# A change to a kernel

A Trainium2 kernel in raw Bass. Each change is traced through the code before it is run; then its result is given, and at the end why.

## The inputs

From the reference program:

~~~python
D_MODEL = 1024
BATCH = 1
SEQ = 256
DEPTH = 2
CHUNK = 64
Q_BLOCK = 128
P_DIM = 256
MLA_HEADS = 8
MLA_NOPE = 64
MLA_ROPE = 32
MLA_V = 64
Q_LORA = 256
KV_LORA = 256
ROPE_BASE = 10000.0
SB_HEADS = 8
SB_DIM = 64
FOX_HEADS = 16
FOX_DIM = 64
D_FF = ((-(-8 * D_MODEL // 3)) + 255) // 256 * 256
DEEPNORM_ALPHA = (2.0 * DEPTH) ** 0.25
DEEPNORM_BETA = (8.0 * DEPTH) ** -0.25
N_EVEN = (DEPTH + 1) // 2
N_ODD = DEPTH // 2
IN_A = Q_LORA + KV_LORA + MLA_ROPE
IN_B = 3 * SB_HEADS * SB_DIM
IN_C = 3 * FOX_HEADS * FOX_DIM + FOX_HEADS
MIX_A = MLA_HEADS * MLA_V + SB_HEADS * SB_DIM
MIX_C = FOX_HEADS * FOX_DIM
DEPTH_2 = 1
D_MIX = D_MODEL
RET_HEADS = 4
RET_DK = 128
RET_DV = 128
RET_CHUNK = 128
NSA_HEADS = 8
NSA_KV_GROUPS = 2
NSA_HPG = NSA_HEADS // NSA_KV_GROUPS
NSA_DH = 64
CMP_LEN = 32
CMP_STRIDE = 16
CMP_HID = 256
SEL_BLOCK = 64
SEL_TOPN = 16
WINDOW = 512
FORCED_SCORE = 1e9
ROPE_THETA = 10000.0
PEER_HEADS = 8
PEER_NKEYS = 128
PEER_TOPK = 16
PEER_DQ = 256
def setup_inputs(seed=0):
    out = dict(first_inputs(seed))
    for name, value in second_inputs(seed + 1).items():
        if name != "x":
            out[name + "_2"] = value
    return out
def setup_inputs(seed=0):
    import zlib
    import numpy as np
    out = dict(_drawn_inputs(seed))
    spreads = {}
    factors = {'a_q_norm': 8.0,
     'a_kv_norm': 8.0,
     'ple_b_gate': 8.0,
     'b_ada_2': 3.448,
     'g_norm_mix_2': 8.0,
     'pe_cmp_k_2': 8.0,
     'pe_cmp_v_2': 8.0,
     'w_cmp_k1_2': 3.569,
     'b_cmp_k1_2': 8.0,
     'w_cmp_k2_2': 3.546,
     'b_cmp_v1_2': 40.966,
     'g_norm_ffn_2': 7.647,
     'g_norm_final_2': 7.789}
    for name, (base, spread) in spreads.items():
        noise = np.random.default_rng([zlib.crc32(name.encode()), seed]).standard_normal(out[name].shape)
        drawn = base * np.exp(spread * noise) if base else spread * noise
        out[name] = __import__('jax').numpy.asarray(drawn.astype(out[name].dtype))
    for name, factor in factors.items():
        out[name] = (out[name] * factor).astype(out[name].dtype)
    return out
~~~

## The kernel

This version passes the check below. Parts that the changes do not touch are left out, as marked.

~~~python
from contextlib import ExitStack
import numpy as np
import concourse.bass as bass
from concourse import mybir
F32 = mybir.dt.float32
F32R = mybir.dt.float32r
U32 = mybir.dt.uint32
ALU = mybir.AluOpType
ACT = mybir.ActivationFunctionType
AX = mybir.AxisListType
ENG = mybir.EngineType
P = 128
S = 256
NT = S // P
D = 1024
KD = D // P
# ... lines 17 to 76 left out
def build(nc, a, out):
# ... lines 78 to 80 left out
    T, C, V, G = pe.e, act.e, dve.e, pool.e
# ... lines 82 to 94 left out
    banks = base.enter_context(nc.psum_tensor("bank", [P, 8 * HALF], F32))
    bank = [banks[:, i * HALF:(i + 1) * HALF] for i in range(8)]
# ... lines 97 to 99 left out
    xs = sb(base, "xs", [P, KD, 2, S], F32R)
    xh, xl = xs[:, :, 0, :], xs[:, :, 1, :]
# ... lines 102 to 137 left out
    def split(q, i=None, low=V):
# ... lines 139 to 144 left out
    def step(products, low=V, hold=False, meantime=None):
# ... lines 146 to 167 left out
    def mm3(o, left, right, start, stop):
        T.matmul(o, left[0], right[0], start=start, stop=False, skip_group_check=True)
        T.matmul(o, left[0], right[1], start=False, stop=False, skip_group_check=True)
        return T.matmul(o, left[1], right[0], start=False, stop=stop, skip_group_check=True)
# ... lines 172 to 178 left out
    def two_k(dst, j, nk, left, need, hold=False, by_token=False, meantime=None):
        def products(h, l):
            ks = (2 * j, 2 * j + 1)
            for a_, b_ in ((0, 0), (0, 1), (1, 0), (1, 1)):
                t, kk = (a_, b_) if by_token else (b_, a_)
                need(ks[kk])
                k, ts, cs = ks[kk], slice(t * P, (t + 1) * P), slice(kk * HALF, (kk + 1) * HALF)
# ... lines 186 to 189 left out
        return step(products, hold=hold, meantime=meantime)
# ... lines 191 to 234 left out
    def keep_running(b, n):
        for _ in range(n):
            T.matmul(b[:, 0:P], ident, iota, start=True, stop=True, skip_group_check=True)
# ... lines 238 to 353 left out
    def rope(dst, src, cos, sin, h, d, scope_tiles, ready, free=None):
        ta, tb = scope_tiles
        hd = d // 2
        cb = cos.unsqueeze(1).broadcast_to([P, h, d])
        s1 = sin[:, 0:hd].unsqueeze(1).broadcast_to([P, h, hd])
        s2 = sin[:, hd:d].unsqueeze(1).broadcast_to([P, h, hd])
# ... lines 360 to 367 left out
    def values(o_banks, col, dv, w, v):
        T.matmul(o_banks[0][:, col:col + dv], w[:, 0:P], v[0], start=True, stop=True, skip_group_check=True)
        T.matmul(o_banks[1][:, col:col + dv], w[:, P:2 * P], v[0], start=True, stop=False, skip_group_check=True)
        return T.matmul(o_banks[1][:, col:col + dv], w[:, 2 * P:3 * P], v[1], start=False, stop=True,
                        skip_group_check=True)
# ... lines 373 to 381 left out
    def values_T(o, w, v, first=True, last=True):
        T.matmul(o, v[0], w[:, 0:S], start=first, stop=False, skip_group_check=True)
        return T.matmul(o[:, P:S], v[1], w[:, S:384], start=False, stop=last, skip_group_check=True)
# ... lines 385 to 394 left out
    def softmax_stream(units, mask, scale, scores, turns, outs, taken, give, masked, fill, opened=None, closing=None,
# ... lines 396 to 419 left out
        for st in range(len(units) + 3):
            u = st
            if u < len(units):
# ... lines 423 to 425 left out
                T.matmul(b[:, 0:P], q[:, 0:P], k[:, 0:P], start=True, stop=True, skip_group_check=True)
                scored = pe.did(T.matmul(b[:, P:3 * P], q[:, P:2 * P], k, start=True, stop=True,
                                         skip_group_check=True))
# ... lines 429 to 526 left out
    for _ in range(11):
        idle = T.matmul(bank[7][:, 0:S], z[:, 0, 0:P], z[:, 0, 0:S], start=True, stop=True, skip_group_check=True)
# ... lines 529 to 547 left out
    def mixer_a():
# ... lines 549 to 588 left out
        def sb_scores(h, b, stop):
            T.matmul(b[:, 0:S], skT[:, h // 2, 0:P], sqT[:, h, :], start=True, stop=stop, skip_group_check=True)
            return pe.did(T.matmul(b[:, S:384], skT[:, h // 2, P:S], sqT[:, h, P:S], start=False, stop=stop,
                                   skip_group_check=True))
# ... lines 593 to 613 left out
        for t in range(NT):
            normed.append(dve.did(V.tensor_tensor(
                cn[:, t, :].rearrange("p (c n) -> p c n", c=2), bank[t][:, :].rearrange("p (c n) -> p c n", c=2),
                sr[:, 2 * t:2 * t + 2].unsqueeze(2).broadcast_to([P, 2, 256]), ALU.mult)))
# ... lines 618 to 649 left out
        for t in range(NT):
            kc = pool.did(G.tensor_copy(ka[:, t, :, NOPE:QKD], kr_t[:, t:t + 1, :].broadcast_to([P, NH, ROPE])))
        later["c"] = load_behind(8, ada["silu_c"][:, :], a["c"].broadcast_to([P, D]), "c")
# ... lines 653 to 705 left out
        later["rows"] = load_behind(pos["q"], rows[:, :, :], a["rows0"].unsqueeze(0).broadcast_to([P, 5, D]), "rows0")
# ... lines 707 to 719 left out
        def sb_sums(h):
            b = zb[h % 2]
            T.wait_ge(*spz[h])
            T.matmul(b[:, 0:384], cst("suffix"), lz[:, h, :], start=False, stop=False, skip_group_check=True)
            cum[h] = pe.did(T.matmul(b[:, P:S], ones, lz[:, h, S:384], start=False, stop=True, skip_group_check=True))
# ... lines 725 to 821 left out
        C.wait_ge(*zf)
        ab = act.did(C.activation(fa[:, :], fz[:, :], ACT.Abs))
        C.wait_ge(*ab)
        ex = act.did(C.activation(fe[:, :], fa[:, :], ACT.Exp, scale=-1.0))
        v_piece(0, 0, 6)
        C.wait_ge(*ex)
        ln = act.did(C.activation(fe[:, :], fe[:, :], ACT.Ln, bias=1.0))
        v_piece(0, 1, 6)
        V.wait_ge(*ln)
        lf = dve.did(V.scalar_tensor_tensor(fz[:, :], fz[:, :], 0.0, fe[:, :], ALU.min, ALU.subtract))
        V.wait_ge(*lf)
        cu = dve.did(V.tensor_tensor_scan(fcum[:, :], fone[:, :], fz[:, :], 0.0, ALU.mult, ALU.add))
        V.wait_ge(*cu)
        cum = dve.did(V.tensor_scalar(fcum[:, :], fcum[:, :], -float(DH ** 0.5), None, ALU.mult))
        G.wait_ge(*cum)
        ld_cum = load(G, kT[DH:DH + 1, :, :], fcum[:, :], "fox_cum")
        head_piece("q", 0, 7)
        head_piece("k", 0, 6)
        head_piece("q", 1, 7)
        def fill(st):
            if st % 4 and st < 17:
                ada_now()
            if st == 0:
                head_piece("k", 1, 6)
            elif st == 1:
                head_piece("q", 2, 7)
            elif st == 2:
                head_piece("k", 2, 6)
                v_piece(1, 0, 7)
            elif st == 3:
                v_piece(1, 1, 7)
            elif st == 4:
                head_piece("q", 3, 6)
                head_piece("k", 3, 7)
            elif st == 5:
                head_piece("q", 4, 6)
            elif st == 6:
                head_piece("k", 4, 7)
                v_piece(2, 0, 6)
            elif st == 7:
                v_piece(2, 1, 6)
            elif st == 8:
                head_piece("q", 5, 7)
                head_piece("k", 5, 6)
            elif st == 9:
                head_piece("q", 6, 7)
            elif st == 10:
                head_piece("k", 6, 6)
                v_piece(3, 0, 7)
            elif st == 11:
                v_piece(3, 1, 7)
            elif st == 12:
                head_piece("q", 7, 6)
                head_piece("k", 7, 7)
            elif st < 16:
                out_piece(0, st - 13)
            else:
                out_piece(1, st - 16)
        units = [(h, qT[0:DH + 1, h, :], kT[0:DH + 1, h, :], [value_pair(vv, s, h) for s in range(2)],
                  None, True, True,
                  lambda h=h: (copied["q", h], copied["k", h], qone, vv_zero, ld_cum)) for h in range(FOXH)]
        inner = softmax_stream(units, cst("causal"), DH ** -0.5, bank[0:2], bank[2:4], bank[4:6], split_mix, give,
                               masked, fill, same_step=True)
        out_piece(0, 3)
        for t in range(NT):
            residual_half(z, st, 0, t, mixed[0], bank[6 + t])
        out_piece(1, 3)
        before_norm = issued()
        norm(first_token["done"], mixed[1], bank[0:2])
        for lane in (act, dve, pool):
            lane.wait(*before_norm)
        inner.close()
        scope.close()
    def ffn(st, scope, layer):
        hh = sb(scope, f"h_high{layer}", [P, KF, S], F32R)
        hl = sb(scope, f"h_low{layer}", [P, KF, S], F32R)
        sg = [sb(scope, f"silu{layer}_{i}", [P, S]) for i in range(3)]
        hf = [sb(scope, f"h_full{layer}_{i}", [P, S]) for i in range(3)]
        s_silu = nc.alloc_semaphore(f"silu_done{layer}")
        s_gate = nc.alloc_semaphore(f"gate_steps{layer}")
        q0 = pos["q"]
        def wide(g, k, h, l):
            ks = slice(k * P, (k + 1) * P)
            T.matmul(g[:, :], h[:, ks], xs[:, k, :, :].rearrange("p a t -> p (a t)"), start=k == 0, stop=False,
                     skip_group_check=True)
            return T.matmul(g[:, 0:S], l[:, ks], xh[:, k, :], start=False, stop=k == KD - 1, skip_group_check=True)
        def products_side_by_side():
            T.wait_ge(s_low, q0 + 2)
            for k in range(KD):
                need_x(k)
                for piece in range(2):
                    h, l = wh[(q0 + piece) % AHEAD], wl[(q0 + piece) % AHEAD]
                    last = wide(bank[3 * piece], k, h, l)
                    if k == KD - 1:
                        last.then_inc(s_used, 1)
        def tile(u, i):
            n3 = 0 if i is None else i * 3
            n9 = 0 if i is None else i * 9
            n15 = 0 if i is None else i * 15
            s = 0 if i is None else i * BODY
            q = q0 + 2 * u
            ga, gb = bank[u % 3], bank[3 + u % 3]
            for piece, g in ((0, ga), (1, gb)):
                if piece == 0:
                    if i is not None or u >= 3:
                        T.wait_ge(s_gate, n15 + 5 * (u - 3) + 2)
                def products(h, l, g=g):
                    for k in range(KD):
                        if i is None:
                            need_x(k)
                        last = wide(g, k, h, l)
                    return last
                if u or i is not None:
                    piece_ops(q + piece, s, products)
                elif piece == 0:
                    products_side_by_side()
                split(q + piece + AHEAD, i)
                if piece == 0:
                    C.wait_ge(s_used, s + (q + 1))
                    if i is not None or u >= 3:
                        C.wait_ge(s_gate, n15 + 5 * (u - 3) + 3)
                    C.activation(sg[u % 3][:, :], ga[:, S:2 * S], ACT.Copy).then_inc(s_silu, 1)
                    V.wait_ge(s_silu, n9 + (3 * u + 1))
                    V.tensor_tensor(sg[u % 3][:, :], ga[:, 0:S], sg[u % 3][:, :], ALU.add).then_inc(s_gate, 1)
            C.wait_ge(s_gate, n15 + (5 * u + 1))
            C.activation(sg[u % 3][:, :], sg[u % 3][:, :], ACT.Silu).then_inc(s_silu, 1)
            C.wait_ge(s_used, s + (q + 2))
            if i is not None or u >= 3:
                C.wait_ge(s_gate, n15 + 5 * (u - 3) + 5)
            C.activation(hf[u % 3][:, :], gb[:, S:2 * S], ACT.Copy).then_inc(s_silu, 1)
            V.wait_ge(s_silu, n9 + (3 * u + 3))
            V.tensor_tensor(hf[u % 3][:, :], gb[:, 0:S], hf[u % 3][:, :], ALU.add).then_inc(s_gate, 1)
            V.wait_ge(s_gate, n15 + (5 * u + 2))
            V.tensor_tensor(hf[u % 3][:, :], sg[u % 3][:, :], hf[u % 3][:, :], ALU.mult).then_inc(s_gate, 1)
            V.wait_ge(s_gate, n15 + (5 * u + 3))
            row = u if i is None else bass.ds(n3 + u, 1)
            hrow = hh[:, row, :] if i is None else hh[:, row, :].rearrange("p a t -> p (a t)")
            lrow = hl[:, row, :] if i is None else hl[:, row, :].rearrange("p a t -> p (a t)")
            V.tensor_copy(hrow, hf[u % 3][:, :]).then_inc(s_gate, 1)
            V.wait_ge(s_gate, n15 + (5 * u + 4))
            V.tensor_tensor(lrow, hf[u % 3][:, :], hrow, ALU.subtract).then_inc(s_gate, 1)
        pf = sb(scope, f"p_f{layer}", [P, 2, S])
        phh = sb(scope, f"p_h{layer}", [P, 2, S], F32R)
        pll = sb(scope, f"p_l{layer}", [P, 2, S], F32R)
        pool.wait((dve.sem, dve.n), (act.sem, act.n), (pe.sem, pe.n))
        ld_p = load(G, pf[:, :, :], a["p_fm"][layer], f"p{layer}")
        for u in range(9):
            tile(u, None)
            if u == 0 and layer == 0:
                act.wait(later["c"])
                ada["cond"] = act.did(C.activation(ada["silu_c"][:, :], ada["silu_c"][:, :], ACT.Silu))
                ada["next"] = 0
            if u < 4:
                xd = x_block(u % 2, u // 2, 0)
            elif u == 4:
                C.wait_ge(*ld_p)
                h = act.did(C.activation(phh[:, :, :], pf[:, :, :], ACT.Copy))
                V.wait_ge(*h)
                p_ready = dve.did(V.tensor_tensor(pll[:, :, :], pf[:, :, :], phh[:, :, :], ALU.subtract))
            else:
                ada_now()
        if layer == 0:
            later["rows01"] = load_rows(0, 2, xd)
        else:
            later["rows23"] = load_rows(2, 4, (s_used, q0 + 20))
            later["rows4"] = load_rows(4, 5, (s_used, q0 + 32))
        with nc.Fori(3, KF // 3, engines=(ENG.PE, ENG.Activation, ENG.DVE)) as i:
            for u in range(3):
                tile(u, i)
# ... lines 991 to 1017 left out
        def gated(g, t, y, between=None):
# ... lines 1019 to 1102 left out
    def load_rows(lo, hi, read):
        G.wait_ge(*read)
        return load(G, rows[:, lo:hi, :], a["rows1"][lo:hi].unsqueeze(0).broadcast_to([P, hi - lo, D]), f"rows1_{lo}")
# ... lines 1106 to 1192 left out
    kdup = {n: sb(inner, f"kdup_{n}", [P, NT, 2, 2, DH]) for n in ("kc", "vc", "ks", "kw")}
# ... lines 1194 to 1200 left out
    kTz = {n: sb(inner, f"kT_{n}", [P, 2, 2, S]) for n in ("ks", "kw")}
# ... lines 1202 to 1232 left out
    for n in ("ks", "kw"):
# ... lines 1234 to 1251 left out
        return step(products, hold=by_token, meantime=meantime)
    def both(b):
# ... lines 1254 to 1257 left out
    def rope_quarter(n, b, h, d, kind, y):
# ... lines 1259 to 1261 left out
        cos = cst(f"cos_{kind}").rearrange("p (t d) -> p t d", t=NT).unsqueeze(2)
        sin = cst(f"sin_{kind}").rearrange("p (t d) -> p t d", t=NT).unsqueeze(2)
        V.wait_ge(*y)
        dve.wait(added.get("last"))
        V.tensor_tensor(ta, src, cos.broadcast_to([P, NT, h, d]), ALU.mult)
        V.tensor_tensor(tb[:, :, :, 0:hd], src[:, :, :, hd:d], sin[:, :, :, 0:hd].broadcast_to([P, NT, h, hd]), ALU.mult)
        read[n] = dve.did(V.tensor_tensor(tb[:, :, :, hd:d], src[:, :, :, 0:hd],
                                          sin[:, :, :, hd:d].broadcast_to([P, NT, h, hd]), ALU.mult))
# ... lines 1270 to 1274 left out
        added[n] = added["last"] = pool.did(G.tensor_tensor(rot[r][:, :, :].rearrange("p t c -> p (t c)"), rtab[0][:, :],
                                                            rtab[1][:, :], ALU.add))
# ... lines 1277 to 1317 left out
    def doubled(n, ta, tb, i):
        for t in range(NT):
            k_ = pool.did(G.tensor_tensor(kdup[n][:, t, :, :, :],
                                          ta[:, t, 2 * i:2 * i + 2, :].unsqueeze(2).broadcast_to([P, 2, 2, DH]),
                                          tb[:, t, 2 * i:2 * i + 2, :].unsqueeze(2).broadcast_to([P, 2, 2, DH]), ALU.add))
        added[n] = added["last"] = k_
    def windows_sum(n, pe_name, free=None):
        V.wait_ge(*turned_in[n])
        dve.wait(free)
        for g in range(2):
            sv_ = shifted[n][:, g, :].rearrange("p (c w) -> p w c", w=16)
            for half in range(2):
                added["sum", n] = dve.did(V.tensor_tensor(
                    win[:, 8 * half:8 * half + 8, g, :], sv_[:, 0:16:2, half:half + NCB],
                    vcol(pe_name, 8 * half, 8).unsqueeze(2).broadcast_to([P, 8, NCB]), ALU.add))
# ... lines 1333 to 1339 left out
    y = both(bank[1])
    dg1 = diagonals(row_diag, 2 * KD)
    rotated_quarter("nq0", bank[1], 4, DH, "n", y, 0)
    y = both(bank[0])
    ga1, ga1_done = row_of(ga1_row, row_diag, dg1)
    rotated_quarter("nq1", bank[0], 4, DH, "n", y, 1)
    y = both(bank[2])
    pair_ab = rope_quarter("kcs", bank[2], 4, DH, "n", y)
    doubled("kc", *pair_ab, 0)
    doubled("ks", *pair_ab, 1)
    turn_quarter("nq0", 0, bank[1], nqT[:, 0:2, :], read["nq0"])
    y = both(bank[3])
    C.wait_ge(*y)
    for t in range(NT):
        vdup = act.did(C.activation(kdup["vc"][:, t, :, :, :],
                                    bank[3][:, t * QC:t * QC + P].rearrange("p (g d) -> p g d", g=2).unsqueeze(2)
                                    .broadcast_to([P, 2, 2, DH]), ACT.Copy))
    vs_in = act.did(C.activation(nvs[:, :, :, DH:P], by_token(bank[3])[:, :, P:QC].rearrange("p t (g d) -> p t g d", g=2), ACT.Copy))
    turn_quarter("nq1", 1, bank[0], nqT[:, 2:4, :], read["nq1"])
    y = both(bank[4])
# ... lines 1360 to 1371 left out
    quarter(bank[6], (xh, xl), 0, need_x, meantime=lambda y: windows_low("vc"))
    turn_key_apart("ks", bank[0], added["ks"], turned_in["nq1"])
# ... lines 1374 to 1378 left out
        last = T.transpose(bank[5][:, S + t * 32:S + t * 32 + 3 * NH], gt_f[:, t * P:(t + 1) * P], ident[0:3 * NH, 0:3 * NH])
# ... lines 1380 to 1409 left out
    def cmp_hidden(n, bias, b):
# ... lines 1411 to 1416 left out
        for m in range(2):
# ... lines 1418 to 1420 left out
            else:
                for g in range(2):
                    last = act.did(C.activation(hidv[:, m, g, :, 0:NCB], src[:, g, :].unsqueeze(1).broadcast_to([P, 4, NCB]),
                                                ACT.Gelu_apprx_tanh, bias=vcol(bias, m)))
        cmp_in["hid", n] = last
    def cmp_values(b):
        pe.wait(cmp_in["hid", "vc"], ld_cmp2)
        for g in range(2):
            for m in range(2):
                v_ = T.matmul(b[:, 384 + g * DH:384 + (g + 1) * DH], hidv[:, m, g, :, :].rearrange("p a c -> p (a c)"),
                              cmp2[:, m, P:P + DH], start=(m == 0), stop=(m == 1), skip_group_check=True)
# ... lines 1432 to 1449 left out
    def cmp_scores(b):
        pe.wait(cmp_in["k"])
        for t in range(NT):
            for m in range(NH // 2):
                last = T.matmul(b[:, t * S + m * 2 * NCB:t * S + (m + 1) * 2 * NCB], nqT[:, m, t * P:(t + 1) * P],
                                kc_pair[:, m // 2, :, :].rearrange("p a c -> p (a c)"), start=True, stop=True,
                                skip_group_check=True)
        s_ = pe.did(last)
        V.wait_ge(*s_)
        for t in range(NT):
            d_ = dve.did(V.scalar_tensor_tensor(
                sc_[:, t, :, :], b[:, t * S:t * S + NH * NCB].rearrange("p (h c) -> p h c", h=NH), DH ** -0.5,
                cst("cmp_add", t * NCB, NCB).unsqueeze(1).broadcast_to([P, NH, NCB]), ALU.mult, ALU.add))
# ... lines 1463 to 1466 left out
        for t in range(NT):
            d_ = dve.did(V.tensor_tensor(sc_[:, t, :, :], sc_[:, t, :, :], cmx[:, t, :].unsqueeze(2).broadcast_to([P, NH, NCB]),
# ... lines 1469 to 1471 left out
    def cmp_weights():
        V.wait_ge(*cmp_in["exp"])
        dve.wait(z1)
        for t in range(NT):
            d_ = dve.did(V.tensor_tensor(pc_[:, t, :, 0:NCB], sc_[:, t, :, :],
                                         cst("cmp_01", t * NCB, NCB).unsqueeze(1).broadcast_to([P, NH, NCB]), ALU.mult))
# ... lines 1478 to 1486 left out
        for t in range(NT):
            cmp_in["weights"] = dve.did(V.tensor_tensor(pc_[:, t, :, :], pc_[:, t, :, :],
                                                        csm[:, t, :].unsqueeze(2).broadcast_to([P, NH, 32]), ALU.mult))
# ... lines 1490 to 1498 left out
    def opened(g):
        pe.wait(zr)
        T.matmul(bank[4][:, :], zrow[:, :], xs[0:1, 0, :, :].rearrange("p a t -> p (a t)"), start=True, stop=False,
                 skip_group_check=True)
    def closing(g):
        pe.wait(cmp_in["turned"], cmp_in["v"])
        for pair_ in range(2):
            last = T.matmul(bank[4][:, pair_ * S:(pair_ + 1) * S], vblk[:, g, 2 * pair_:2 * pair_ + 2, :].rearrange("p h d -> p (h d)"),
                            pcT[:, g, :], start=False, stop=pair_ == 1, skip_group_check=True)
        return pe.did(last)
    def ret_scores(h, b, free):
        pe.wait(turned_in["rq0"], turned_in["rq1"], turned_in["rk0"], turned_in["rk1"] if h >= 2 else None, free)
        T.matmul(b[:, 0:S], rkT[:, h, 0:P], rqT[:, h, :], start=True, stop=True, skip_group_check=True)
        decayed["scores", h] = pe.did(T.matmul(b[:, S:384], rkT[:, h, P:S], rqT[:, h, P:S], start=True, stop=True,
                                               skip_group_check=True))
# ... lines 1514 to 1662 left out
    for h in range(NH):
        own = slice(0, P) if h % 2 else slice(DH, 3 * DH)
        for branch, kn, vt in ((1, "ks", nvs), (2, "kw", nvw)):
# ... lines 1666 to 1678 left out
    def residual_quarter(g, y):
        gs = slice(g * QC, (g + 1) * QC)
        V.wait_ge(*y)
        m = dve.did(V.tensor_tensor(resid[g % 2][:, :, :], by_token(outs_of[g]),
                                    ga1[:, gs].unsqueeze(1).broadcast_to([P, NT, QC]), ALU.mult))
        V.wait_ge(*m)
        summed[g] = dve.did(V.tensor_tensor(x[:, :, gs], x[:, :, gs], resid[g % 2][:, :, :], ALU.add))
    def square_quarter(g, t, ready):
        gs = slice(g * QC, (g + 1) * QC)
        C.wait_ge(*ready)
        act.wait(squared.get((g - 2, t)))
        c0 = g % 2 * QC
        squared[g, t] = act.did(C.activation(rmix[:, t, c0:c0 + QC], x[:, t, gs], ACT.Square, accum_out=ss2[:, t, g:g + 1]))
        return squared[g, t]
    for g in range(3):
        out_piece(g, 1, meantime=lambda y, g=g: residual_quarter(g, y))
        if g:
            for t in range(NT):
                square_quarter(g - 1, t, summed[g - 1])
    out_piece(3, 0)
    for t in range(NT):
        s_ = square_quarter(2, t, summed[2])
    rms_begin(ss2, 3, s_)
    y = out_piece(3, 1, by_token=True)
    gs = slice(3 * QC, D)
    V.wait_ge(*first_token["done"])
    m = dve.did(V.tensor_tensor(resid[1][:, 0, :], outs_of[3][0][:, 0:QC], ga1[:, gs], ALU.mult))
    V.wait_ge(*m)
    xd = dve.did(V.tensor_tensor(x[:, 0, gs], x[:, 0, gs], resid[1][:, 0, :], ALU.add))
    s0 = square_quarter(3, 0, xd)
    V.wait_ge(*y)
    m = dve.did(V.tensor_tensor(resid[1][:, 1, :], outs_of[3][1][:, 0:QC], ga1[:, gs], ALU.mult))
    rms_token(ss2, 3, 0, s0)
    V.wait_ge(*m)
    xd = dve.did(V.tensor_tensor(x[:, 1, gs], x[:, 1, gs], resid[1][:, 1, :], ALU.add))
    rms_token(ss2, 3, 1, square_quarter(3, 1, xd))
    release()
    stream_scope.close()
    inner.close()
    xn = sb(scope, "x_normed", [P, NT, D])
    xg = sb(scope, "x_gained", [P, KD, S])
    rms_operand(1, x, bank[4:8], xn, xg)
    release()
    scope.close()
    early.close()
    peer = ExitStack()
    WA = sb(peer, "weighted", [P, NE, S])
    iT = sb(peer, "route_i", [P, S])
    jT = sb(peer, "route_j", [P, S])
    wT = sb(peer, "route_w", [P, S])
    spare = WA[:, FIRST:NE, :].rearrange("p j t -> p (j t)")
    taken_to = [0]
    def carve(*shape, dt=F32):
        n = int(np.prod(shape))
        v = spare[:, taken_to[0]:taken_to[0] + n]
        taken_to[0] += n
        if dt is not F32:
            v = v.bitcast(dt)
        if len(shape) == 1:
            return v
        letters = "abcde"[:len(shape)]
        return v.rearrange(f"p ({' '.join(letters)}) -> p {' '.join(letters)}", **dict(zip(letters, shape)))
    keys = carve(2 * PH, NE)
    ld_keys = load(G, keys, a["subkeys"], "subkeys")
    qp = [carve(S) for i in range(4)]
    sc1 = [carve(NT, NE) for i in range(2)]
    sc2 = [carve(NE) for i in range(2)]
    V16 = carve(NT, 2 * PH, TOPK)
    I16 = carve(NT, 2 * PH, TOPK, dt=U32)
    I16f = carve(NT, 2 * PH, TOPK)
    s_gelu = nc.alloc_semaphore("gelu_done")
    q0 = pos["q"] + 2 * PH
    def down(q, s, u, n, first=False):
        if not first:
            T.wait_ge(s_gelu, n + (u - 2))
        def products(h, l):
            for k in range(KD):
                last = mm3(bank[4 + u % 3][:, 0:S], (h[:, k * P:(k + 1) * P], l[:, k * P:(k + 1) * P]),
                           (xh[:, k, :], xl[:, k, :]), k == 0, k == KD - 1)
            return last
        piece_ops(q, s, products)
    s_right = nc.alloc_semaphore("right_half_copied")
# ... lines 1761 to 1780 stand in the diff
        split(q0 + u + AHEAD, i, low=G)
        C.wait_ge(s_used, n + (q0 + u + 1))
        row = WA[:, u, :] if i is None else WA[:, bass.ds(n + u, 1), :].rearrange("p a t -> p (a t)")
        C.activation(row, bank[4 + u % 3][:, 0:S], ACT.Gelu_apprx_tanh).then_inc(s_gelu, 1)
    top = {}
    moved, scored, copied = {}, {}, {}
    QB = [bank[0], bank[1], bank[7]]
    def feature_pair(dst):
        q = pos["q"]
        T.wait_ge(s_low, q + 2)
        for k in range(KD):
            need_x(k)
            for i in range(2):
                h, l = wh[(q + i) % AHEAD], wl[(q + i) % AHEAD]
                last = mm3(dst[i], (h[:, k * P:(k + 1) * P], l[:, k * P:(k + 1) * P]), (xh[:, k, :], xl[:, k, :]),
                           k == 0, k == KD - 1)
                if k == KD - 1:
                    last.then_inc(s_used, 1)
        pos["q"] = q + 2
        split(q + AHEAD)
        split(q + 1 + AHEAD)
        return (s_used, q + 2)
    for st in range(2 * PH + 3):
        ph = st
        if ph == 0:
            pair_done = feature_pair([QB[0][:, 0:S], QB[1][:, 0:S]])
        elif 2 <= ph < 2 * PH:
            pe.wait(moved.get(ph - 3))
            if ph == 2:
                G.wait_ge(s_low, pos["q"] + AHEAD)
            y = feature_piece(QB[ph % 3][:, 0:S], low=G)
        elif ph >= 2 * PH:
            lead_tile(ph - 2 * PH, None)
        if ph < 2 * PH:
            act.wait(y if ph >= 2 else pair_done, scored.get(ph - 4))
            moved[ph] = act.did(C.activation(qp[ph % 4], QB[ph % 3][:, 0:S], ACT.Copy))
        ph = st - 3
        if ph < 0:
            continue
        pe.wait(moved[ph], ld_keys, copied.get(ph - 2))
        b2 = bank[2 + ph % 2]
        for t in range(NT):
            last = T.matmul(b2[:, t * P:(t + 1) * P], qp[ph % 4][:, t * P:(t + 1) * P], keys[:, ph, :],
                            start=True, stop=True, skip_group_check=True)
        scored[ph] = pe.did(last)
        act.wait(scored[ph], top.get(ph - 2))
        copied[ph] = act.did(C.activation(sc1[ph % 2], b2[:, 0:S].rearrange("p (t n) -> p t n", t=NT), ACT.Copy))
        dve.wait(copied[ph])
        for t in range(NT):
            s_, r_ = sc1[ph % 2][:, t, :], sc2[t]
            v8, i8 = V16[:, t, ph, :], I16[:, t, ph, :]
            m = dve.did(V.max(v8[:, 0:8], s_))
            dve.wait(m)
            V.max_index(i8[:, 0:8], v8[:, 0:8], s_)
            m = dve.did(V.match_replace(r_, v8[:, 0:8], s_, -3.0e38))
            dve.wait(m)
            m = dve.did(V.max(v8[:, 8:16], r_))
            dve.wait(m)
            top[ph] = dve.did(V.max_index(i8[:, 8:16], v8[:, 8:16], r_))
    for u in range(3, BODY):
        lead_tile(u, None)
    act.wait(moved[2 * PH - 1], top[2 * PH - 1])
    rows = bank[7].rearrange("p (n w k) -> p n w k", w=2, k=TOPK)
    turned_in = act.did(C.activation(bank[7], V16.rearrange("p t n k -> p (t n k)"), ACT.Copy))
    ci = act.did(C.activation(I16f, I16, ACT.Copy))
    with nc.Fori(1, FIRST // BODY - 1, engines=(ENG.PE, ENG.Activation, ENG.Pool)) as i:
        for u in range(BODY):
            lead_tile(u, i)
    NC_ = 64
    cand = carve(NT * PH, NC_)
    cand2 = carve(NC_)
    TV = carve(NT * PH, TOPK)
    TJ = carve(NT * PH, TOPK, dt=U32)
    IJ = carve(2, NT, PH, TOPK)
    Wt = carve(NT, PH, TOPK)
    wsum = carve(NT, PH)
    cols = V16.rearrange("p t (h w) k -> p (t h) w k", w=2)
    dve.wait(turned_in)
    at = 0
    for lo, n_a, n_b in ((0, 1, 16), (1, 3, 8), (4, 4, 4), (8, 8, 1)):
        m = dve.did(V.tensor_tensor(cand[:, :, at:at + n_a * n_b].rearrange("p n (a b) -> p n a b", b=n_b),
                                    rows[:, :, 0, lo:lo + n_a].unsqueeze(3).broadcast_to([P, NT * PH, n_a, n_b]),
                                    cols[:, :, 1, 0:n_b].unsqueeze(2).broadcast_to([P, NT * PH, n_a, n_b]), ALU.add))
# ... lines 1864 to 1877 left out
    count, start_ = carve(S), carve(S)
# ... lines 1879 to 1902 left out
    io16 = iota[:, 0:TOPK].unsqueeze(1).broadcast_to([P, PH * TOPK, TOPK])
    for w in range(2):
        for t in range(NT):
            pos_ = places[w][:, t * P:(t + 1) * P].unsqueeze(2).broadcast_to([P, PH * TOPK, TOPK])
            idx_ = I16f[:, t, w:2 * PH:2, :].unsqueeze(2).broadcast_to([P, PH, TOPK, TOPK])
# ... lines 1908 to 1914 left out
    s1 = dve.did(V.tensor_tensor(W3, TV, TV[:, :, 0:1].broadcast_to([P, NT * PH, TOPK]), ALU.subtract))
# ... lines 1916 to 1922 left out
    for t in range(NT):
        wd = dve.did(V.tensor_tensor(Wt[:, t, :, :], Wt[:, t, :, :], wsum[:, t, :].unsqueeze(2).broadcast_to([P, PH, TOPK]),
# ... lines 1925 to 1945 left out
    def onehots(g):
        toks = slice(TB * g, TB * g + TB)
        iota_b = iota.unsqueeze(1).broadcast_to([P, TB, NE])
        if g >= 2:
            V.wait_ge(s_wp, g - 1)
        V.tensor_tensor(oh_i[g % 2][:, :, :], iota_b, iT[:, toks].unsqueeze(2).broadcast_to([P, TB, NE]), ALU.is_equal)
        V.tensor_tensor(oh_j[g % 2][:, :, :], iota_b, jT[:, toks].unsqueeze(2).broadcast_to([P, TB, NE]),
# ... lines 1953 to 1959 left out
    def route_product(g):
# ... lines 1961 to 1963 left out
        for k in range(TB):
            last = T.matmul(bank[g % 4][:, k * P:(k + 1) * P], oh_i[g % 2][:, k, :], oh_j[g % 2][:, k, :],
                            start=True, stop=True, skip_group_check=True)
# ... lines 1967 to 1984 left out
    def late_gelu(g):
        v, n = FIRST + g, TB * g
        C.wait_ge(s_whole, g + 1)
# ... lines 1988 to 2053 left out
    def weigh(q, s, u, n, first=False):
# ... lines 2055 to 2059 left out
        C.wait_ge(s_whole, n + (v - FIRST + 1))
# ... lines 2061 to 2063 left out
    def parts(u, n, used, s, last=False):
# ... lines 2065 to 2071 left out
    def up(q, s, u, n, last=False):
# ... lines 2073 to 2120 left out
        up(q, n, u, n, last=i is not None or v > 0)
# ... lines 2122 to 2138 left out
    ld_g = load(G, ring[g_slot][:, :], a["g_final"].broadcast_to([P, D]), "g_final")
# ... lines 2140 to 2185 left out
def constants():
# ... lines 2187 to 2192 left out
    def rope_table(d):
# ... lines 2194 to 2197 left out
        both = lambda v: v.reshape(NT, P, d).transpose(1, 0, 2).reshape(P, NT * d)
        return both(np.concatenate([c, c], 1)), both(np.concatenate([-s, s], 1))
# ... lines 2200 to 2217 left out
    keep = np.concatenate([np.eye(P), np.broadcast_to(idx[None, :], (P, P)), np.ones((P, P))], 1).astype(np.float32)
# ... lines 2219 to 2300 left out
~~~

## The check

Each version is built for the chip and then run in the instruction-level simulator with its race detector on. The run must end, and the outputs must be finite and agree with the reference within bounds. A version can fail by a data race, a semaphore race, a deadlock, NaN or inf, wrong values, a read of memory that it has not written, or a refusal by the build. The simulator fills memory that was never written with NaN and refuses most reads of bytes that still belong to an earlier tile.

## Change 1, to the kernel above

~~~diff
--- before.py
+++ after.py
@@ -1761,20 +1761,21 @@
     s_whole = nc.alloc_semaphore("halves_added")
     def down_wide(q, s, v, n):
         T.wait_ge(s_gelu, n + (v - 2))
-        b = bank[4 + v % 3]
+        b = bank[4 + v % 3][:, 0:S]
+        both = b.unsqueeze(1).broadcast_to([P, 2, S])
         def products(h, l):
             for k in range(KD):
                 ks = slice(k * P, (k + 1) * P)
-                T.matmul(b[:, :], h[:, ks], xs[:, k, :, :].rearrange("p a t -> p (a t)"), start=k == 0, stop=False,
-                         skip_group_check=True)
-                last = T.matmul(b[:, 0:S], l[:, ks], xh[:, k, :], start=False, stop=k == KD - 1, skip_group_check=True)
+                T.matmul(b, l[:, ks], xh[:, k, :], start=k == 0, stop=False, skip_group_check=True)
+                last = T.matmul(both, h[:, ks], xs[:, k, :, :], start=False, stop=k == KD - 1,
+                                skip_group_check=True)
             return last
         piece_ops(q, s, products)
     def whole_tile(g, v, n):
         b = bank[4 + v % 3]
-        C.activation(g[:, :], b[:, S:2 * S], ACT.Copy).then_inc(s_right, 1)
+        C.activation(g[:, :], b[:, 0:S], ACT.Copy).then_inc(s_right, 1)
         V.wait_ge(s_right, n + (v - FIRST + 1))
-        V.tensor_tensor(g[:, :], b[:, 0:S], g[:, :], ALU.add).then_inc(s_whole, 1)
+        V.tensor_copy(g[:, :], g[:, :]).then_inc(s_whole, 1)
     def lead_tile(u, i):
         n = 0 if i is None else i * BODY
         down(q0 + u, n, u, n, first=i is None and u < 3)
~~~

### Trace

1. The diff, hunk by hunk.
   - `down_wide`: `b` becomes columns 0:256 of bank 4, 5 or 6. `both` is that slice with a middle dimension of step 0 and count 2, shape [128, 2, 256].
   - `down_wide`, products: the `l` product comes first with `start=k == 0`. The `h` product over `xs[:, k, :, :]` comes second, writes `both` with `start=False`, and carries the stop.
   - `whole_tile`: ScalarE copies `b[:, 0:S]` instead of `b[:, S:2 * S]`. VectorE copies `g` onto itself instead of adding `b[:, 0:S]`. `s_right` and `s_whole` each still get one increment.

2. Names. `both` inside `down_wide` is a local assigned before `products` is called, so the module-level `def both(b)` keeps its meaning elsewhere. `whole_tile` sets its own `b` from `bank[4 + v % 3]`, so the narrowed `b` does not leak into it.

3. Shapes. `xs` is [P, KD, 2, S], so `xs[:, k, :, :]` is [128, 2, 256], which is 512 moving columns as before. Those bytes are the same `xh` and `xl` halves, so no new input bytes are read. The `l` product reads `xh[:, k, :]`, 256 columns, into 256 columns. The stationary slices `h[:, ks]` and `l[:, ks]` are 128 by 128, as in the removed lines. The output stays within one 2 KiB bank.

4. Does the new order of start lose anything? For k = 0, the `l` product has start true: it clears the bank's written-bits and writes columns 0:256, setting their bits. The `h` product then has start false and meets set bits, so it is meant to add. For k = 1 to 6 both products have start false. For k = 7 the last `h` product carries stop. Had the doubled output carried start, its second half would have overwritten the first; the diff avoids that.

5. Who still reads columns 256:512? The removed lines read them only in `whole_tile`, through the ScalarE copy, and that copy now reads 0:256. The late readers `late_gelu` and `weigh` wait on `s_whole`; the lines after the waits are left out. No printed line reads the right half after the change.

6. Do the waits still order the bank? TensorE waits `s_gelu >= n + (v - 2)` before refilling the bank used three tiles earlier. The ScalarE copy out of the bank precedes `s_right`, VectorE waits for that value, and `s_whole` follows. For v = FIRST the VectorE wait is n + 1, for FIRST + 1 it is n + 2: the counts are unchanged. VectorE no longer touches the bank at all, so a bank conflict can only become rarer. The order closes.

7. Is `V.tensor_copy(g[:, :], g[:, :])` sound? Input and output are the same bytes. The Trainium skill's VectorE page warns of partial overlap, where a second port writes ahead of reads. Here the overlap is exact, so each port rewrites the element it has read. The copy waits on `s_right`, and the Gelu waits on `s_whole`. It leaves `g` as ScalarE put it, so the finished sum must already stand in columns 0:256.

8. Does it? The `h` product names each PSUM word twice. Take k = 0 and column 5. After the `l` product the word holds l·xh(5). The `h` instruction produces element (0, 5) = h·xh(5) and element (1, 5) = h·xl(5), both aimed at column 5. The wanted result is l·xh + h·xh + h·xl, which needs the second add to see the first add of the same instruction.

9. What supports that? The Trainium skill's PSUM page says that where the bit is set the current output element is accumulated into the destination element. It describes this for a destination pattern and measures no matmul whose pattern repeats an address; the Trainium skill does not say that two elements of one instruction accumulate in turn. Its DMA page says of a repeated destination within one accumulating transfer that additions are lost, but that is a different engine.

10. The size of the risk if the instruction is carried out as one read of the old output, one add and one write. Column 5 then ends as l·xh + h·xl, because the later element replaces the earlier one. For every k from 0 to 7 the term h·xh is dropped, and that is the main product: `l` and `xl` are only the low residues of the split. The hidden value for tiles FIRST and above would be a sum of tiny corrections, near zero, and the Gelu of it near zero. That is finite, far outside an error of rounding, and reaches every expert tile from FIRST on.

11. Correcting step 4: the phrase "meant to add" covers only sums between instructions. Between the two halves of one instruction nothing printed orders a read after a write, and no semaphore can be put there. Under element-by-element accumulation 256 columns apart the value would be right.

12. Legality of the operand: the partition step is one row, and the later dims are step 0 count 2 and step 1 count 256, which fit start and step pairs. No printed rule refuses it, though a check on writes through a broadcast view would stop the build.

13. Weighing. Names, shapes, written-bits, semaphores, bank reuse and the in-place copy all close. The one open access is `T.matmul(both, h[:, ks], xs[:, k, :, :], start=False, ...)`. If its repeated addresses keep only the last addend, h·xh is lost on every schedule and the outputs come out finite and wrong. A pass requires sequential accumulation inside one instruction. The forecast is wrong values, with a pass as the close second and a refusal third.

Verdict before the run: it gives wrong values (chance of passing: 42 in 100).

### Result

The version was refused by the build.

~~~text
AssertionError: Matmult output 0 (bank): the access pattern [[4096, 128], [0, 2], [1, 256]] ([step, count] pairs, steps in elements) names some elements more than once. No semaphore wait can go between two writes of one instruction, and bass does not define which of them stays (an accumulating DMA loses additions). Name each element once, or split the instruction into several, each waiting for the one before to complete.
  line 2019, in build: down_wide(q1 + g, 0, FIRST + g, 0)
  line 1773, in down_wide: piece_ops(q, s, products)
  line 143, in piece_ops: products(wh[q % AHEAD], wl[q % AHEAD]).then_inc(s_used, 1)
  line 1770, in products: last = T.matmul(both, h[:, ks], xs[:, k, :, :], start=False, stop=k == KD - 1,
~~~

## Trying a fix

Steps 8 and 12 found it: in [[4096, 128], [0, 2], [1, 256]], the pair [0, 2] is the broadcast `both`, set off at line 1770. A repair needs separate `xh` and `xl` products into `b`; `mm3` already accumulates that way. No other printed matmul output is broadcast.

~~~diff
--- before.py
+++ after.py
@@ -1763,11 +1763,10 @@
         T.wait_ge(s_gelu, n + (v - 2))
         b = bank[4 + v % 3][:, 0:S]
-        both = b.unsqueeze(1).broadcast_to([P, 2, S])
         def products(h, l):
             for k in range(KD):
                 ks = slice(k * P, (k + 1) * P)
                 T.matmul(b, l[:, ks], xh[:, k, :], start=k == 0, stop=False, skip_group_check=True)
-                last = T.matmul(both, h[:, ks], xs[:, k, :, :], start=False, stop=k == KD - 1,
-                                skip_group_check=True)
+                T.matmul(b, h[:, ks], xh[:, k, :], start=False, stop=False, skip_group_check=True)
+                last = T.matmul(b, h[:, ks], xl[:, k, :], start=False, stop=k == KD - 1, skip_group_check=True)
             return last
         piece_ops(q, s, products)
~~~

Each output now names every element once, and three products per `k` add into columns 0:256 after the first one starts the group. `last` still carries the only `s_used` increment, so the counts hold. The extra matmul needs no space. What remains is the exact in-place `V.tensor_copy` and any left-out reader of the right half; neither looks likely to fail, so a pass is expected. Chance of passing: 88 in 100.

The patched version passed the check.

The pass confirms that the build accepts outputs that name each word once, and that the in-place `V.tensor_copy` and readers of columns 0:256 agree with the reference; nothing was run on a chip. The patch cures the fault. It gives up only the single 512-column `h` product, now two of 256 columns. The sum in the left half and the plain copies stay. No other printed place needs mending.

## Why change 1 failed

The rule that decides the case comes from the message: an output access pattern must name each element once, because no semaphore wait can go between two writes of one instruction. Before the change, the wide product wrote 512 distinct columns through `b[:, :]`, and VectorE added the halves afterwards.

On a chip. The build refuses this version, so no program exists and nothing reaches a chip.

The trace in hindsight. The trace found the right access but forecast the wrong outcome. Step 12 stopped short: "No printed rule refuses it, though a check on writes through a broadcast view would stop the build." It tested the operand only for encoding, named the deciding check, and let it go. Step 13 then ranked "a refusal third".

The printed code showed the repeat before any run: `broadcast_to([P, 2, S])` on a matmul output is a step of 0 with a count above 1. The DMA page that step 9 cites names that form for a DMA destination, and tells the author to name each element once. Step 9 set this aside as "a different engine", although the message gives the same reason for a single instruction. A refusal at build comes before any value is computed, so both a pass and wrong values depended on the check that step 12 named and step 13 ranked last.

Step 10's arithmetic, with h·xh lost, was never run. The patched version does not test it either, since its two `h` products are separate instructions. Its pass does bear out step 7's reading of the in-place copy.

Step 2 calls `def both(b)` module-level, but its indentation shows it nested in a function; the point that the local `both` in `down_wide` does not disturb it still holds.

Step 4 states that with start on the doubled output "its second half would have overwritten the first" and that the diff avoids this. Nothing supports that order: the message says that it is not defined which of the two writes stays, and the repeat is there with or without start.

To carry over. When a change turns an instruction's output into a broadcast view, check that its access pattern still names each element once, which a step of 0 with a count above 1 does not: the builder refuses a matmul output that names an element twice, before any question of how the two writes would combine.
